# A change to a kernel

A Trainium2 kernel in Tile. Each change is traced through the code before it is run; then its result is given, and at the end why.

## The inputs

From the reference program:

~~~python
D_MODEL = 2048
BATCH = 1
SEQ = 256
DEPTH = 1
MEM_LEN = 256
EPS = 1e-6
DN_HEADS = 8
DN_DK = 128
DN_DV = 128
DN_CONV = 4
DN_CHUNK = 64
SWA_HEADS = 8
SWA_KV_HEADS = 2
SWA_DH = 64
WINDOW = 128
SB_HEADS = 4
SB_DH = 128
SB_BLOCK = 128
X_HEADS = 4
X_DH = 128
D_FF = 4096
FFN_CONV = 3
N_BRANCH = 3
DN_QK_WIDTH = DN_HEADS * DN_DK
DN_WIDTH = DN_HEADS * DN_DV
SWA_WIDTH = SWA_HEADS * SWA_DH
SWA_KV_WIDTH = SWA_KV_HEADS * SWA_DH
SB_WIDTH = SB_HEADS * SB_DH
X_WIDTH = X_HEADS * X_DH
IN_SIZES = (2 * DN_QK_WIDTH + DN_WIDTH, DN_WIDTH, DN_HEADS, DN_HEADS, SWA_WIDTH, 2 * SWA_KV_WIDTH, 3 * SB_WIDTH, N_BRANCH * D_MODEL)
IN_COLS = sum(IN_SIZES)
N_MIXERS = 3
N_HEADS = 16
HEAD_DIM = D_MODEL // N_HEADS
D_FF_2 = 4 * D_MODEL
CONV_WIDTH = 31
MOBA_BLOCK = 256
MOBA_TOPK = 3
MOBA_Q_CHUNK = 16
FOX_Q_BLOCK = 128
NORM_EPS = 1e-6
NEG_INF = -1e30
LAYER_MIXERS = tuple(i % N_MIXERS for i in range(DEPTH))
N_CONV = LAYER_MIXERS.count(0)
N_MOBA = LAYER_MIXERS.count(1)
def setup_inputs(seed=0):
    out = dict(first_inputs(seed))
    for name, value in second_inputs(seed + 1).items():
        if name != "x":
            out[name + "_2"] = value
    return out
def setup_inputs(seed=0):
    import zlib
    import numpy as np
    out = dict(_drawn_inputs(seed))
    spreads = {}
    factors = {'norm_mix': 3.388,
     'dn_norm': 8.0,
     'swa_sinks': 29.897,
     'norm_xattn': 8.0,
     'norm_mem': 8.0,
     'norm_ffn': 3.843,
     'norm1_g_2': 4.765,
     'norm2_g_2': 3.184,
     'conv_b_in_2': 4.668,
     'conv_ln_g_2': 4.112,
     'conv_ln_b_2': 4.734,
     'conv_b_out_2': 3.021,
     'conv_dw_b_2': 7.448}
    for name, (base, spread) in spreads.items():
        noise = np.random.default_rng([zlib.crc32(name.encode()), seed]).standard_normal(out[name].shape)
        drawn = base * np.exp(spread * noise) if base else spread * noise
        out[name] = jnp.asarray(drawn.astype(out[name].dtype))
    for name, factor in factors.items():
        out[name] = (out[name] * factor).astype(out[name].dtype)
    return out
~~~

## The kernel

This version passes the check below. Parts that the changes do not touch are left out, as marked.

~~~python
import math
from contextlib import ExitStack
import numpy as np
import concourse.bass as bass
import concourse.tile as tile
from concourse import mybir
F32 = mybir.dt.float32
F32R = mybir.dt.float32r
AF = mybir.ActivationFunctionType
ALU = mybir.AluOpType
AX = mybir.AxisListType
PSUM = bass.MemoryType.PSUM
D = 2048
T = 256
EPS = 1e-6
SWA_ORDER = [0, 4, 1, 5, 2, 6, 3, 7]
PAR = {}
_at = 0
for _n, _c in [
    ("nxat", 16), ("nmem", 16), ("nffn", 16), ("nfin", 16), ("dnconv", 96), ("dnnorm", 1),
    ("ffnconv", 192), ("n1", 16), ("n2", 16), ("b_in", 32), ("dww", 496), ("dwb", 16), ("lng", 16),
    ("lnb", 16), ("bout", 16), ("modb", 96), ("c", 16), ("alog", 8), ("dtb", 8), ("sinks", 8),
# ... lines 23 to 25 left out
NPAR = _at
CST = {}
# ... lines 28 to 31 left out
NCST = _at
# ... lines 33 to 40 left out
def shape_constants():
    a = np.zeros((128, NCST), np.float32)
    b = np.zeros((128, NCS1), np.float32)
    def put(arr, table, name, val):
        o, c = table[name]
        arr[:, o : o + c] = np.asarray(val, np.float32).reshape(128, c)
# ... lines 47 to 54 left out
    put(a, CST, "fold", np.tile(np.eye(32), (4, 1)))
# ... lines 56 to 59 left out
    for l in range(5):
        s = 1 << l
        lvl[:, l] = (r // (2 * s) == c // (2 * s)) & ((r // s) % 2 == 0) & ((c // s) % 2 == 1)
    put(b, CS1, "lvl", lvl)
    put(b, CS1, "causal", (c >= r) * 128.0 ** -0.5)
    big = 1e30
    q = p[:, None]
    d0 = q - p[None, :]
    put(b, CS1, "dist0", np.where(d0 >= 0, d0, big))
    d1 = q + 128 - np.arange(256)[None, :]
    put(b, CS1, "dist1", np.where((d1 >= 0) & (d1 < 128), d1, big))
    diag = np.where(p[:, None] < p[None, :], 0.0, -big)
    put(b, CS1, "negm", np.concatenate([diag, np.zeros((128, 128)), diag], 1))
    put(b, CS1, "rtri", p[:, None] >= p[None, :])
    return a, b
def build(tc, I, out, dbg=None, stop=None):
    nc = tc.nc
    V, A, G, PE, SY = nc.vector, nc.scalar, nc.gpsimd, nc.tensor, nc.sync
    MUL, ADD, SUB, MAX, MIN = ALU.mult, ALU.add, ALU.subtract, ALU.max, ALU.min
    dbg = dbg or {}
    root = ExitStack()
    def open_pool(name, bufs=1, space=None, stack=root, reuse=True):
        kw = dict(name=name, bufs=bufs)
        if space is not None:
            kw["space"] = space
        elif reuse:
            kw["reuse_waits"] = "tile"
        return stack.enter_context(tc.tile_pool(**kw))
    def dump(name, ap):
        if name in dbg:
            SY.dma_start(dbg[name], ap)
    def f(ap):
        return ap.bitcast(F32)
    def bc(ap, n):
        return ap.unsqueeze(1).to_broadcast([ap.shape[0], n, ap.shape[1]])
    def bcl(ap, n):
        return ap.unsqueeze(2).to_broadcast([ap.shape[0], ap.shape[1], n])
    cp = open_pool("cp")
    ring = open_pool("ring")
    pp = open_pool("pp", space=PSUM)
    sm1 = ExitStack()
    pmain = open_pool("pmain", space=PSUM, stack=sm1)
    par = cp.tile([128, NPAR], F32, name="par")
    cst = cp.tile([128, NCST], F32, name="cst")
    def P(name, i=0, n=1):
        o = PAR[name][0] + i
        return par[:, o : o + n]
    def C0(name):
        o, c = CST[name]
        return cst[:, o : o + c]
    ident, ones = C0("ident"), C0("ones")
    ones_r = cp.tile([128, 128], F32R, name="ones_r")
    K_EPS, K_LNS, K_LNH = (C0("k")[:, i : i + 1] for i in range(3))
    XA = cp.tile([128, 2, 16, 258], F32R, name="XA")
    H = cp.tile([128, 16, 256], F32, name="H")
    def rstd_tile(name):
        return cp.tile([128, 256], F32, name=name, tag="rstd", bufs=2)
    def side(name, shape=(128, 512)):
        return pp.tile(list(shape), F32, name=name, tag="side", bufs=3)
    def main(name):
        return pmain.tile([128, 2, 256], F32, name=name, tag="main", bufs=3)
    def att(name):
        return pmain.tile([128, 512], F32, name=name, tag="att", bufs=2)
    class Stream:
        def __init__(self):
            self.n, self.early, self.then = 0, {}, {}
        def ahead(self, ap):
            self.early[self.key(ap)] = self.sub(ap)
        def key(self, ap):
            return ap.tensor.name, ap.offset
        def sub(self, ap):
            if self.key(ap) in self.early:
                return self.early.pop(self.key(ap))
            i = self.n
            self.n += 1
            raw = ring.tile([128, 4, 256], F32, name=f"raw{i}", tag="raw", bufs=RAW)
            self.load = SY.dma_start(raw.rearrange("p a b -> p (a b)"), ap)
            hi = ring.tile([128, 4, 256], F32R, name=f"whi{i}", tag="whi", bufs=HI)
            lo = ring.tile([128, 4, 256], F32R, name=f"wlo{i}", tag="wlo", bufs=LO)
            A.copy(hi, raw)
            V.tensor_tensor(lo, raw, f(hi), op=SUB)
            self.then.pop(i, lambda: None)()
            return hi, lo
    RAW, HI, LO = 4, 3, 3
    W = Stream()
    def unit(ps, w, subs, X, kt0=0, n=256, wide=True):
        one = ps.shape[2] <= 256
        if wide and not one:
            for si, s in enumerate(subs):
                hi, lo = W.sub(w[s])
                for q in range(4):
                    kt = kt0 + si * 4 + q
                    both = X(slice(0, 2), kt)[:, :, :256]
                    for j in range(2):
                        wh, wl = hi[:, q, j * 128 : j * 128 + 128], lo[:, q, j * 128 : j * 128 + 128]
                        PE.matmul(ps[:, j].rearrange("p (a b) -> p a b", a=2), wh, both, start=si == 0 and q == 0, stop=False)
                        PE.matmul(ps[:, j, :256], wl, both[:, 0], start=False, stop=si == len(subs) - 1 and q == 3)
            U = W.spare(f"wide{W.n}")
            A.copy(U, ps[:, :, 256:])
            V.tensor_tensor(ps[:, :, :256], ps[:, :, :256], U, op=ADD)
            return
        for si, s in enumerate(subs):
            hi, lo = W.sub(w[s])
            for q in range(4):
                kt = kt0 + si * 4 + q
                st = si == 0 and q == 0
                sp = si == len(subs) - 1 and q == 3
                xh, xl = X(0, kt)[:, :n], X(1, kt)[:, :n]
                for j in range(2):
                    wh, wl = hi[:, q, j * 128 : j * 128 + 128], lo[:, q, j * 128 : j * 128 + 128]
                    PE.matmul(ps[:, j, :n], wh, xh, start=st and not (one and j), stop=False)
                    PE.matmul(ps[:, j, :n], wh, xl, start=False, stop=False)
                    PE.matmul(ps[:, j, :n], wl, xh, start=False, stop=sp and (j == 1 or not one))
    def unit_tok(ps, w, subs, X):
        for si, s in enumerate(subs):
            hi, lo = W.sub(w[s])
            for q in range(4):
                kt = si * 4 + q
                st, sp = kt == 0, kt == len(subs) * 4 - 1
                for t in range(2):
                    xh, xl = (X(i, kt)[:, t * 128 : t * 128 + 128] for i in range(2))
                    PE.matmul(ps[:, t, :256], xh, hi[:, q], start=st and t == 0, stop=False)
                    PE.matmul(ps[:, t, :256], xh, lo[:, q], start=False, stop=False)
                    PE.matmul(ps[:, t, :256], xl, hi[:, q], start=False, stop=sp and t == 1)
    def of(t):
        return lambda i, kt: t[:, i, kt, :]
    def split_scaled(dst, kt, src, g):
        A.activation(dst[:, 0, kt, :256], src, AF.Copy, scale=g)
        V.scalar_tensor_tensor(dst[:, 1, kt, :256], src, g, f(dst[:, 0, kt, :256]), op0=MUL, op1=SUB)
    class Stats:
        def __init__(self, pool, name, tag="sacc", sqtag="ssq", engine=None, bufs=2):
            self.pool, self.name, self.n, self.sqtag, self.engine = pool, name, 0, sqtag, engine
            self.bufs = bufs
            self.acc = pool.tile([128, 2, 256], F32, name=name + "_acc", tag=tag, bufs=1)
        def add(self, src, scale=None):
            if self.n == 0:
                sq = self.acc
            else:
                sq = self.pool.tile([128, 2, 256], F32, name=f"{self.name}_sq{self.n}", tag=self.sqtag, bufs=self.bufs)
            if self.engine is not None:
                self.engine.tensor_tensor(sq, src, src, op=MUL)
            elif scale is None:
                A.activation(sq, src, AF.Square)
            else:
                for j in range(2):
                    A.activation(sq[:, j], src[:, j], AF.Square, scale=scale[j])
            if self.n:
                G.tensor_tensor(self.acc, self.acc, sq, op=ADD)
            self.n += 1
        def total(self):
            ps = side(self.name + "_ps")
            hi = self.pool.tile([128, 2, 256], F32R, name=self.name + "_hi", tag=self.sqtag, bufs=self.bufs)
            lo = self.pool.tile([128, 2, 256], F32R, name=self.name + "_lo", tag=self.sqtag, bufs=self.bufs)
            A.copy(hi, self.acc)
            V.tensor_tensor(lo, self.acc, f(hi), op=SUB)
            for i in range(4):
                PE.matmul(ps[:, :256], ones_r, (hi, lo)[i // 2][:, i % 2], start=i == 0, stop=i == 3)
            return ps[:, :256]
        def token_columns(self, dst):
            ps = side(self.name + "_pc")
            for t in range(2):
                for j in range(2):
                    PE.matmul(ps[:, t : t + 1], self.acc[:, j, t * 128 : t * 128 + 128], ones[:, :1], start=j == 0, stop=j == 1)
            self.rsqrt(dst, ps[:, :2], 1.0 / D)
        def rsqrt(self, dst, src, scale):
            A.activation(dst, src, AF.Ln, bias=K_EPS, scale=scale)
            A.activation(dst, dst, AF.Exp, scale=-0.5)
        def rstd(self, dst):
            self.rsqrt(dst, self.total(), 1.0 / D)
            return dst
    s1 = ExitStack()
    p1 = open_pool("p1", stack=s1)
    p1b = open_pool("p1b", stack=s1)
    cs1 = p1b.tile([128, NCS1], F32, name="cs1")
    nmix = p1.tile([128, 16], F32, name="nmix")
    def C1(name):
        o, c = CS1[name]
        return cs1[:, o : o + c]
    A.preload_act_table_set("natural_log_exp_and_others")
    wi = I["w_in"]
    stx = Stats(p1, "stx", "X", "sil", G, 3)
    SY.dma_start(nmix, I["nmix"])
    rx = rstd_tile("rx")
    rxt = p1.tile([128, 2], F32, name="rxt")
    def load_x(i):
        hb = H[:, 2 * i : 2 * i + 2, :]
        SY.dma_start(hb, I["xT"][:, 2 * i : 2 * i + 2, :])
        for kt in (2 * i, 2 * i + 1):
            split_scaled(XA, kt, H[:, kt, :], nmix[:, kt : kt + 1])
    def rest():
        load_x(7)
        W.ahead(wi[17][0])
        with tc.issue_after(W.load.ins):
            SY.dma_start(cst, I["cst"])
            A.copy(ones_r, ones)
            SY.dma_start(par, I["par"])
        for i in range(8):
            stx.add(H[:, 2 * i : 2 * i + 2, :])
        stx.rstd(rx)
        stx.token_columns(rxt)
    for i in range(7):
        load_x(i)
        if i % 2 and i < 6:
            W.ahead(wi[16][i // 2])
    W.then[3] = rest
    XAf = of(XA)
    Y = H
    def scaled(dst, ps, r):
        V.tensor_tensor(dst, ps[:, :, :256], bc(r, 2), op=MUL)
    def log_exp_next():
        tc.keep_in_program_order(A.preload_act_table_set("natural_log_exp_and_others"))
    def sigmoid_into(dst, x):
        A.activation(dst, x, AF.Exp, scale=-1.0)
        V.tensor_scalar(dst, dst, 3e38, None, op0=MIN)
        A.activation(dst, dst, AF.Ln, bias=1.0)
        A.activation(dst, dst, AF.Exp, scale=-1.0)
    def silu_into(dst, x, y, name):
        e = p1.tile([128, 2, 256], F32, name=name + "_e", tag="sil", bufs=3)
        sigmoid_into(e, x)
        V.tensor_tensor(dst, x, e, op=MUL)
    def dn_unit(u, blocks, dst, name):
        ps = main(name)
        unit(ps, wi[u], range(4), XAf)
        U = p1.tile([128, 2, 259], F32, name=name + "_u", tag="cu", bufs=2)
        G.memset(U[:, :, 0:3], 0.0)
        scaled(U[:, :, 3:259], ps, rx)
        acc = p1.tile([128, 2, 256], F32, name=name + "_a", tag="ca", bufs=2)
        more = p1.tile([128, 2, 256], F32, name=name + "_m", tag="sil", bufs=3)
        for j, b in enumerate(blocks):
            A.activation(acc[:, j], U[:, j, 0:256], AF.Copy, scale=P("dnconv", b * 4))
            A.activation(more[:, j], U[:, j, 1:257], AF.Copy, scale=P("dnconv", b * 4 + 1))
        G.tensor_tensor(acc, acc, more, op=ADD)
        for j, b in enumerate(blocks):
            for w in range(2, 4):
                V.scalar_tensor_tensor(acc[:, j], U[:, j, w : w + 256], P("dnconv", b * 4 + w), acc[:, j], op0=MUL, op1=ADD)
        silu_into(dst, acc, None, name)
    def column_sums(ps, src, hi, lo):
        A.copy(hi, src)
        G.tensor_tensor(lo, src, f(hi), op=SUB)
        PE.matmul(ps, ones_r, hi, start=True, stop=False)
        PE.matmul(ps, ones_r, lo, start=False, stop=True)
    def unit_length(q, name):
        flat = q.rearrange("p w c -> p (w c)")
        sq = p1.tile([128, 512], F32, name=name + "_s", tag="sil", bufs=3)
        hi = p1.tile([128, 512], F32R, name=name + "_h", tag="sil", bufs=3)
        lo = p1.tile([128, 512], F32R, name=name + "_l", tag="ca", bufs=2)
        G.tensor_tensor(sq, flat, flat, op=MUL)
        ps = side(name)
        column_sums(ps, sq, hi, lo)
        rs = p1.tile([128, 512], F32, name=name + "_r", tag="sil", bufs=3)
        A.activation(rs, ps, AF.Ln, bias=K_EPS)
        A.activation(rs, rs, AF.Exp, scale=-0.5)
        V.tensor_tensor(flat, flat, rs, op=MUL)
    def dn_project(gr, fill=iter(())):
        qk = p1.tile([128, 4, 2, 256], F32, name=f"qk{gr}", tag="qk", bufs=2)
        v = p1.tile([128, 4, 256], F32, name=f"v{gr}", tag="v", bufs=2)
# ... lines 316 to 327 left out
    def dn_core(gr, qk, v):
        n_ = f"g{gr}"
        hs = slice(4 * gr, 4 * gr + 4)
        def tmp(name, shape, tag, bufs=1, dtype=F32):
            return p1.tile(list(shape), dtype, name=name + n_, tag=tag, bufs=bufs)
        GB = []
# ... lines 334 to 344 left out
        E = tmp("E", (128, 2, 4, 128), "E")
        ET = tmp("ET", (128, 2, 4, 128), "ET")
        V.tensor_scalar(E, D1, 0.0, None, op0=MAX)
        V.tensor_scalar(ET, D1, 0.0, None, op0=MIN)
# ... lines 349 to 383 left out
        X = tmp("X", (128, 8, 128), "X")
        VV = tmp("VV", (128, 8, 128), "VV")
# ... lines 386 to 418 left out
            def tiles(name):
                return [side(f"{name}{c}{o.start}{n_}")[o].rearrange("p (m c) -> p m c", m=512 // c)[:, :8] for o in ups]
# ... lines 421 to 425 left out
            for o, pr in zip(ups, tiles("py")):
# ... lines 427 to 437 left out
        ps = side("wt" + n_)
# ... lines 439 to 442 left out
        S = tmp("S", (128, 4, 128), "kbg")
        for t in range(2):
# ... lines 445 to 448 left out
            for h in range(4):
                PE.matmul(pr[:, h], VV[:, t * 4 + h], vb[:, t, h], start=True, stop=t == 0)
                if t:
                    PE.matmul(pr[:, h], qk[:, h, 1, cs], S[:, h], start=False, stop=True)
            V.tensor_copy(vn, pr)
            ps = side(f"po{t}{n_}")
            po = ps.rearrange("p (h i) -> p h i", h=4)
            for h in range(4):
                if t:
                    PE.matmul(po[:, h], S[:, h], qk[:, h, 0, cs], start=True, stop=False)
                PE.matmul(po[:, h], vn[:, h], ET8[:, t * 4 + h], start=t == 0, stop=True)
            A.copy(v[:, :, cs], po)
# ... lines 461 to 467 left out
    def dn_finish(gr, v):
        n_ = f"f{gr}"
        hs = slice(4 * gr, 4 * gr + 4)
        def tmp(name, shape, tag, dtype=F32):
            return p1.tile(list(shape), dtype, name=name + n_, tag=tag)
        rs = tmp("ors", (128, 4, 256), "t4")
        sq = tmp("osq", (128, 4, 256), "kbg")
        hi = tmp("osqh", (128, 4, 256), "kdec", F32R)
        lo = tmp("osql", (128, 4, 256), "vb", F32R)
        G.tensor_tensor(sq, v, v, op=MUL)
        for i in range(2):
            ps = side(f"on{i}{n_}")
            column_sums(ps, *(x[:, 2 * i : 2 * i + 2].rearrange("p a b -> p (a b)") for x in (sq, hi, lo)))
            r2 = rs[:, 2 * i : 2 * i + 2].rearrange("p a b -> p (a b)")
            A.activation(r2, ps, AF.Ln, bias=K_EPS, scale=1.0 / 128)
# ... lines 483 to 485 left out
    def z_units():
        for i in range(4):
            ps = main(f"z{i}")
            unit(ps, wi[12 + i], range(4), XAf)
            U = p1.tile([128, 2, 256], F32, name=f"z{i}_u", tag="ca", bufs=2)
            scaled(U, ps, rx)
            silu_into(Y[:, 2 * i : 2 * i + 2], U, None, f"z{i}")
    sixw = p1b.tile([128, 6, 256], F32, name="swa6", tag="six", bufs=2)
    for i in range(3):
        ps = main(f"swa{i}")
        unit(ps, wi[16 + i], range(4), XAf)
        if i == 1:
# ... lines 498 to 503 left out
    def swa_attention():
        six = sixw
        vtok = p1b.tile([128, 2, 128], F32, name="swavt")
        ps = att("swavtp")
# ... lines 508 to 510 left out
        for t in range(2):
            nk = 128 * (t + 1)
            dist = C1(f"dist{t}")
            for u in range(2):
                n_ = f"{t}{u}"
                pu = slice(64 * u, 64 * u + 64)
                s = p1b.tile([128, 4, 256], F32, name="s" + n_, tag="sw", bufs=3)
# ... lines 518 to 525 left out
                mx = p1b.tile([128, 4, 4], F32, name="mx" + n_, tag="mx", bufs=2)
# ... lines 527 to 538 left out
                pT = p1b.tile([128, 2, 4, 128], F32, name="pT" + n_, tag="sw", bufs=3)
# ... lines 540 to 550 left out
    def sb_units(hh):
        six = p1b.tile([128, 6, 256], F32, name=f"sb6{hh}", tag="six", bufs=2)
        for i in range(2):
            ps = main(f"sbqk{hh}{i}")
            unit(ps, wi[19 + 2 * hh + i], range(4), XAf)
            scaled(six[:, 2 * i : 2 * i + 2], ps, rx)
        ps = main(f"sbv{hh}")
        unit_tok(ps, wi[23 + hh], range(4), XAf)
        for t in range(2):
            A.activation(six[:, 4 + t], ps[:, t, :256], AF.Copy, scale=rxt[:, t : t + 1])
        return six
    def sb_attention(hh):
        six = sb_units(hh)
        for i in range(2):
# ... lines 565 to 569 left out
            zt = p1b.tile([128, 2, 384], F32, name="zt" + n_, tag="sw", bufs=3)
# ... lines 571 to 577 left out
            ps = att("sr" + n_)
            PE.matmul(ps[:, 0:384], C1("rtri"), e, start=True, stop=False)
            PE.matmul(ps[:, 128:256], ones, e[:, 256:384], start=False, stop=True)
            V.tensor_tensor(zm, zm, ps[:, :384], op=SUB)
            A.activation(zm, zm, AF.Exp)
            yield
            ps = att("so" + n_)
            PE.matmul(ps[:, 0:256], six[:, 4, i * 128 : i * 128 + 128], zm[:, 0:256], start=True, stop=False)
            PE.matmul(ps[:, 128:256], six[:, 5, i * 128 : i * 128 + 128], zm[:, 256:384], start=False, stop=True)
            A.copy(Y[:, 12 + 2 * hh + i], ps[:, :256])
            yield
    def weave(*chains):
        chains = list(chains)
        while chains:
            chains = [c for c in chains if next(c, c) is not c]
    def chain(*parts):
        for p in parts:
            yield from p
    pab = main("pab")
    for si in range(2):
        hi, lo = (w.rearrange("p a b -> p (a b)").rearrange("p (k m) -> p k m", m=128) for w in W.sub(I["w_ab"][si]))
        for q in range(8):
            kt = si * 8 + q
            xh, xl = XA[:, 0, kt, :256], XA[:, 1, kt, :256]
            PE.matmul(pab[:, 0], hi[:, q], xh, start=kt == 0, stop=False)
            PE.matmul(pab[:, 0], hi[:, q], xl, start=False, stop=False)
            PE.matmul(pab[:, 0], lo[:, q], xh, start=False, stop=kt == 15)
    abT = p1.tile([16, 256], F32, name="abT", tag="D1")
    V.tensor_tensor(abT, pab[:16, 0], rx[:16], op=MUL)
# ... lines 607 to 609 left out
    ab = p1.tile([128, 2, 16], F32, name="ab")
    V.tensor_copy(ab.rearrange("p a b -> p (a b)"), pat[:, :32])
    sm = p1.tile([128, 10, 16], F32, name="sm")
    def S16(i):
        return sm[:, i].rearrange("p (t h) -> p t h", t=2)
    g_, be, gc, egc, kdc, bec = (S16(i) for i in range(6))
    t0, t1 = S16(6), S16(7)
    V.tensor_tensor(t0, ab[:, :, 0:8], bc(P("dtb", 0, 8), 2), op=ADD)
    V.scalar_tensor_tensor(t1, t0, -1.0, t0, op0=MUL, op1=MIN)
    A.activation(t1, t1, AF.Exp)
    A.activation(t1, t1, AF.Ln, bias=1.0)
    V.scalar_tensor_tensor(t0, t0, 0.0, t1, op0=MAX, op1=ADD)
    ea = p1.tile([128, 8], F32, name="ea")
    A.activation(ea, P("alog", 0, 8), AF.Exp)
    V.scalar_tensor_tensor(g_, t0, -1.0, bc(ea, 2), op0=MUL, op1=MUL)
    A.activation(be, ab[:, :, 8:16], AF.Exp, scale=-1.0)
    V.tensor_scalar(be, be, 1.0, None, op0=ADD)
    V.reciprocal(be, be)
    pg = side("pg")
    gflat = sm[:, 0]
    PE.matmul(pg[:, 0:16], C1("tri"), gflat, start=True, stop=True)
    PE.matmul(pg[:, 16:32], ones, gflat, start=True, stop=True)
    V.tensor_copy(sm[:, 2], pg[:, 0:16])
    A.activation(sm[:, 3], sm[:, 2], AF.Exp)
    V.tensor_tensor(sm[:, 4], pg[:, 16:32], sm[:, 2], op=SUB)
    A.activation(sm[:, 4], sm[:, 4], AF.Exp)
    V.tensor_tensor(sm[:, 5], sm[:, 1], sm[:, 3], op=MUL)
    dump("gc", gc)
    dump("be", be)
    qk0, v0 = dn_project(0, swa_attention())
    core0 = dn_core(0, qk0, v0)
    for _ in range(3):
        next(core0, None)
    qk1, v1 = dn_project(1, core0)
    weave(core0)
    weave(dn_core(1, qk1, v1), chain(*(sb_attention(hh) for hh in range(2))))
    z_units()
    dn_finish(0, v0)
    dn_finish(1, v1)
    dump("Y", Y)
    s1.close()
    if stop == "mix":
        sm1.close()
        root.close()
        return
    late = open_pool("late")
    def operand(name):
        stack = ExitStack()
        return open_pool(name, stack=stack).tile([128, 2, 16, 256], F32R, name=name), stack
    XC, sC = operand("XC")
    XB, sB = operand("XB")
    XBf, XCf = of(XB), of(XC)
    mod = late.tile([128, 96], F32, name="mod")
    cs = late.tile([128, 16], F32, name="cs")
    def ev(name):
        return late.tile([128, 2, 256], F32, name=name, tag="ev", bufs=7)
    W.spare = ev
    def gemv():
        sigmoid_into(cs, P("c", 0, 16))
        V.tensor_tensor(cs, cs, P("c", 0, 16), op=MUL)
        for gi in range(12):
            acc = [late.tile([128, 1024], F32, name=f"macc{gi}_{i}", tag=f"macc{i}") for i in range(2)]
            for kt in range(16):
                raw = late.tile([128, 1024], F32, name=f"mw{gi}_{kt}", tag="mw", bufs=3)
                SY.dma_start(raw, I["mod_w"][kt * 128 : kt * 128 + 128, gi * 1024 : gi * 1024 + 1024])
                ck = cs[:, kt : kt + 1]
                if kt == 0:
                    V.tensor_scalar(acc[0], raw, ck, None, op0=MUL)
                elif kt == 1:
                    A.activation(acc[1], raw, AF.Copy, scale=ck)
                elif kt % 2 == 0:
                    V.scalar_tensor_tensor(acc[0], raw, ck, acc[0], op0=MUL, op1=ADD)
                else:
                    A.activation(raw, raw, AF.Copy, scale=ck)
                    G.tensor_tensor(acc[1], acc[1], raw, op=ADD)
                if kt < 15:
                    yield
            G.tensor_tensor(acc[0], acc[0], acc[1], op=ADD)
            V.transpose(acc[1], acc[0])
            part = late.tile([128, 32], F32, name=f"mpart{gi}", tag="mpart", bufs=2)
            V.tensor_reduce(part, acc[1].rearrange("p (a b) -> p a b", b=32), axis=AX.X, op=ADD)
            ps = side(f"mod{gi}")
            for b in range(4):
                PE.matmul(ps[32 * b : 32 * b + 32, :8], C0("fold"), part[:, b : 32 : 4], start=True, stop=True)
            V.tensor_tensor(mod[:, gi * 8 : gi * 8 + 8], ps[:, :8], P("modb", gi * 8, 8), op=ADD)
            yield
    modulation = gemv()
    def tick(n):
        for _ in range(n):
            next(modulation, None)
    def split_plain(dst, src, scale=None):
        A.activation(dst(0), src, AF.Copy, scale=1.0 if scale is None else scale)
        if scale is None:
            V.tensor_tensor(dst(1), src, f(dst(0)), op=SUB)
        else:
            V.scalar_tensor_tensor(dst(1), src, scale, f(dst(0)), op0=MUL, op1=SUB)
    def blocks(t, lo, hi):
        return lambda i: t[:, i, lo:hi, :256]
    for i in range(4):
        split_plain(blocks(XC, 4 * i, 4 * i + 4), Y[:, 4 * i : 4 * i + 4])
    G.dma_start(H, I["xT"])
    def gates(n):
        th = []
        for i in range(3):
            ps = main(f"gate{n}_{i}")
            unit(ps, wi[25 + 3 * n + i], range(4), XAf)
            U = ev(f"gu{n}_{i}")
            scaled(U, ps, rx)
            if n < NEXP:
                sigmoid_into(U, U)
            else:
                A.activation(U, U, AF.Tanh, scale=0.5)
                if n == 7 and i == 2:
                    log_exp_next()
            th.append(U)
            if n:
                tick(2)
        return th
    NEXP = 2
    ahead = gates(0)
    for n in range(8):
        th = ahead
        if n < 7:
            ahead = gates(n + 1)
        for i, (subs, kt0) in enumerate((((0, 1), 0), ((2,), 8), ((3,), 12))):
            ps = main(f"br{n}_{i}")
            unit(ps, I["w_br"][n], subs, XCf, kt0)
            if n < NEXP:
                V.tensor_tensor(th[i], th[i], ps, op=MUL)
            else:
                V.scalar_tensor_tensor(th[i], th[i], 1.0, ps, op0=ADD, op1=MUL)
        G.tensor_tensor(th[0], th[0], th[1], op=ADD)
        G.tensor_tensor(th[0], th[0], th[2], op=ADD)
        split_plain(blocks(XB, 2 * n, 2 * n + 2), th[0], None if n < NEXP else 0.5)
        tick(2)
    def residual(ps, n, gains, gi, stats):
        hb = H[:, 2 * n : 2 * n + 2, :]
        V.tensor_tensor(hb, hb, ps[:, :, :256], op=ADD)
        for j in range(2):
            kt = 2 * n + j
            split_scaled(XA, kt, H[:, kt, :], gains[:, gi + kt : gi + kt + 1])
        stats.add(hb)
    st1 = Stats(late, "st1")
    for n in range(8):
        ps = main(f"wo{n}")
        unit(ps, I["w_o"][n], range(4), XBf)
        residual(ps, n, par, PAR["nxat"][0], st1)
        tick(2)
    dump("h1", H)
    if stop == "wo":
        sB.close()
        sC.close()
        sm1.close()
        root.close()
        return
    stm = Stats(late, "stm", "sacc2")
    for i in range(8):
        mt = ev(f"mem{i}")
        G.dma_start(mt, I["memT"][:, 2 * i : 2 * i + 2, :])
        for j in range(2):
            kt = 2 * i + j
            split_scaled(XC, kt, mt[:, j], P("nmem", kt))
        stm.add(mt)
    sB.close()
    sx = ExitStack()
    px = open_pool("px", stack=sx)
    rm = px.tile([128, 256], F32, name="rm")
    rmt = px.tile([128, 2], F32, name="rmt")
    stm.rstd(rm)
    stm.token_columns(rmt)
    r1 = st1.rstd(rstd_tile("r1"))
    kT = px.tile([128, 4, 256], F32, name="xkT")
    xv = px.tile([128, 2, 512], F32, name="xv")
    xq = px.tile([128, 4, 256], F32, name="xq")
    xy = px.tile([128, 2, 4, 256], F32R, name="xy")
    for i in range(2):
        ps = main(f"xk{i}")
        unit(ps, I["w_xkv"][i], range(4), XCf)
        scaled(kT[:, 2 * i : 2 * i + 2], ps, rm)
    for i in range(2):
        ps = main(f"xq{i}")
        unit(ps, I["w_xq"][i], range(4), XAf)
        V.scalar_tensor_tensor(xq[:, 2 * i : 2 * i + 2], ps[:, :, :256], 128.0 ** -0.5, bc(r1, 2), op0=MUL, op1=MUL)
    pts = []
    for t in range(2):
        p = px.tile([128, 4, 256], F32, name=f"xp{t}", tag="xp", bufs=2)
        mx = px.tile([128, 2, 4], F32, name=f"xmx{t}", tag="xmx", bufs=2)
        m, den = mx[:, 0], mx[:, 1]
        for i in range(2):
            ps = side(f"xs{t}{i}")
            pr = ps.rearrange("p (h i) -> p h i", h=2)
            for j in range(2):
                PE.matmul(pr[:, j], xq[:, 2 * i + j, t * 128 : t * 128 + 128], kT[:, 2 * i + j], start=True, stop=True)
            m2 = m[:, 2 * i : 2 * i + 2]
            V.tensor_reduce(m2, pr, axis=AX.X, op=MAX)
            V.tensor_scalar(m2, m2, -1.0, None, op0=MUL)
            for j in range(2):
                h = 2 * i + j
                A.activation(p[:, h], pr[:, j], AF.Exp, bias=m[:, h : h + 1], accum_out=den[:, h : h + 1])
        V.reciprocal(den, den)
        V.tensor_tensor(p, p, bcl(den, 256), op=MUL)
        pts.append(p)
    for i in range(2):
        ps = main(f"xv{i}")
        unit_tok(ps, I["w_xkv"][2 + i], range(4), XCf)
        for t in range(2):
            A.activation(xv[:, t, i * 256 : i * 256 + 256], ps[:, t, :256], AF.Copy, scale=rmt[:, t : t + 1])
    for t in range(2):
        pT = px.tile([128, 2, 4, 128], F32, name=f"xpT{t}", tag="xpT")
        for kb in range(2):
            ps = side(f"xpt{t}{kb}")
            pr = ps.rearrange("p (h i) -> p h i", h=4)
            for h in range(4):
                PE.transpose(pr[:, h], pts[t][:, h, kb * 128 : kb * 128 + 128], ident)
            V.tensor_copy(pT[:, kb], pr)
        ps = side(f"xo{t}")
        pr = ps.rearrange("p (h i) -> p h i", h=4)
        for h in range(4):
            for kb in range(2):
                PE.matmul(pr[:, h], xv[:, kb, h * 128 : h * 128 + 128], pT[:, kb, h], start=kb == 0, stop=kb == 1)
        A.copy(xy[:, 0, :, t * 128 : t * 128 + 128], pr)
        V.tensor_tensor(xy[:, 1, :, t * 128 : t * 128 + 128], pr, f(xy[:, 0, :, t * 128 : t * 128 + 128]), op=SUB)
    st2 = Stats(late, "st2")
    for n in range(8):
        ps = main(f"wxo{n}")
        unit(ps, I["w_xo"][n], [0], of(xy))
        residual(ps, n, par, PAR["nffn"][0], st2)
    sx.close()
    dump("h2", H)
    if stop == "xo":
        sC.close()
        sm1.close()
        root.close()
        return
    sm1.close()
    pmain2 = open_pool("pmain2", space=PSUM)
    def main(name):
        return pmain2.tile([128, 2, 512], F32, name=name, tag="main", bufs=2)
    XB, sB = operand("XB2")
    sf = ExitStack()
    pf = open_pool("pf", stack=sf)
    r2 = st2.rstd(rstd_tile("r2"))
    def hid(i, kt):
        return XB[:, i, kt, :] if kt < 16 else XC[:, i, kt - 16, :]
    for n in range(32):
        ps = main(f"up{n}")
        unit(ps, I["w_up"][n], range(4), XAf)
        U = pf.tile([128, 2, 258], F32, name=f"fu{n}", tag="fu", bufs=2)
        G.memset(U[:, :, 0:2], 0.0)
        scaled(U[:, :, 2:258], ps, r2)
        acc = ev(f"fa{n}")
        for j in range(2):
            w = 3 * (32 * j + n)
            A.activation(acc[:, j], U[:, j, 0:256], AF.Copy, scale=P("ffnconv", w))
            for k in range(1, 3):
                V.scalar_tensor_tensor(acc[:, j], U[:, j, k : k + 256], P("ffnconv", w + k), acc[:, j], op0=MUL, op1=ADD)
        A.activation(acc[:, 0], acc[:, 0], AF.Silu)
        if n == 31:
            log_exp_next()
        V.tensor_tensor(acc[:, 0], acc[:, 0], acc[:, 1], op=MUL)
        split_plain(lambda i: hid(i, n), acc[:, 0])
        tick(2)
    sf.close()
    ge = late.tile([128, 4, 16], F32, name="ge")
    g1e, g2e, og, bo = (ge[:, i] for i in range(4))
    V.tensor_tensor(g1e, P("nfin", 0, 16), P("n1", 0, 16), op=MUL)
    V.scalar_tensor_tensor(g1e, mod[:, 16:32], 1.0, g1e, op0=ADD, op1=MUL)
    st3 = Stats(late, "st3")
    st4 = Stats(late, "st4", "sacc2")
    for n in range(8):
        ps = main(f"dn{n}")
        unit(ps, I["w_down"][n], range(8), hid)
        residual(ps, n, g1e, 0, st3)
        st4.add(H[:, 2 * n : 2 * n + 2, :], [P("nfin", 2 * n + j) for j in range(2)])
        tick(8)
    sB.close()
    sC.close()
    dump("h3", H)
    dump("mod", mod)
    if stop == "ffn":
        root.close()
        return
    def put_shift(sh):
        A.copy(XA[:, 0, :, 256], sh)
        V.tensor_tensor(XA[:, 1, :, 256], sh, f(XA[:, 0, :, 256]), op=SUB)
    G.memset(f(XA[:, :, :, 257]), 0.0)
    put_shift(mod[:, 0:16])
    XB, sB = operand("XB3")
    XBf = of(XB)
    sv = ExitStack()
    pv = open_pool("pv", stack=sv)
    VO = pv.tile([128, 16, 2, 129], F32, name="VO")
    G.memset(VO[:, :, :, 128], 1.0)
    def half(ap):
        return ap.rearrange("p (t c) -> p t c", t=2)
    rr = None
    def vt(name, tag, n=2, bufs=2):
        return pv.tile([128, n, 256], F32, name=name, tag=tag, bufs=bufs)
    r3 = rstd_tile("r3")
    ra = pv.tile([128, 256], F32, name="ra")
    la = pv.tile([128, 4, 256], F32, name="la")
    npiv, piv, sd, nmr = (la[:, i] for i in range(4))
    LNP = 4
    st3.rstd(r3)
    t4 = st4.total()
    V.tensor_tensor(ra, r3, r3, op=MUL)
    V.scalar_tensor_tensor(ra, t4, 1.0 / D, ra, op0=MUL, op1=MUL)
    A.activation(ra, ra, AF.Ln, bias=K_EPS)
    A.activation(ra, ra, AF.Exp, scale=-0.5)
    V.tensor_tensor(ra, ra, r3, op=MUL)
    pln, gram = side("pln")[:, :256], side("gram")[:, :258].rearrange("p (t c) -> p t c", t=2)
    for n in range(16):
        ps = main(f"ci{n}")
        unit(ps, I["cw_in"][n], range(4), XAf, n=258, wide=False)
        bcol = pv.tile([128, 2], F32, name=f"cb{n}", tag="cb", bufs=2)
        o = PAR["b_in"][0] + n
        V.tensor_tensor(bcol, ps[:, :, 256], par[:, o : o + 17 : 16], op=ADD)
        U = vt(f"cu{n}", "cu")
        scaled(U, ps, ra)
        A.activation(U[:, 1], U[:, 1], AF.Sigmoid, bias=bcol[:, 1:2])
        if n == 15:
            log_exp_next()
        Q = pv.tile([128, 286], F32, name=f"cq{n}", tag="cq", bufs=2)
        G.memset(Q[:, 0:30], 0.0)
        V.scalar_tensor_tensor(Q[:, 30:286], U[:, 0], bcol[:, 0:1], U[:, 1], op0=ADD, op1=MUL)
        o, w = VO[:, n, :, :128], PAR["dww"][0] + 31 * n
        NP, NE = (16, 1) if n < 13 else ((14, 4), (9, 9), (6, 14))[n - 13]
        pa = vt(f"pa{n}", "pa", 1)[:, 0]
        A.activation(pa, Q[:, 0:256], AF.Identity, scale=par[:, w : w + 1], bias=P("dwb", n))
        for k in range(1, NP):
            pt = vt(f"pt{n}_{k}", "pt", 1, 3)[:, 0]
            A.activation(pt, Q[:, k : k + 256], AF.Copy, scale=par[:, w + k : w + k + 1])
            G.tensor_tensor(pa, pa, pt, op=ADD)
        if NE:
            pe = side(f"pe{n}")[:, :256]
            for k in range(31 - NE, 31):
                dg = pv.tile([128, 128], F32, name=f"dg{n}_{k}", tag="dg", bufs=8)
                A.activation(dg, ident, AF.Copy, scale=par[:, w + k : w + k + 1])
                PE.matmul(pe, dg, Q[:, k : k + 256], start=k == 31 - NE, stop=k == 30)
        for k in range(NP, 31 - NE):
            qk, wk = half(Q[:, k : k + 256]), par[:, w + k : w + k + 1]
            if k > NP:
                V.scalar_tensor_tensor(o, qk, wk, o, op0=MUL, op1=ADD)
            elif n < LNP:
                V.tensor_scalar(o, qk, wk, None, op0=MUL)
            else:
                V.scalar_tensor_tensor(o, qk, wk, half(npiv), op0=MUL, op1=ADD)
        if NE:
            V.tensor_tensor(pa, pa, pe, op=ADD)
        (V if NE else G).tensor_tensor(o, o, half(pa), op=ADD)
        todo = [n]
        if n < LNP:
# ... lines 962 to 966 left out
        for b in todo:
# ... lines 968 to 970 left out
            for t in range(2):
                PE.matmul(gram[:, t], o[:, t], VO[:, b, t], start=b == 0 and t == 0, stop=b == 15 and t == 1)
    ps = side("lnsum")
    with tc.manual_schedule(engines={mybir.EngineType.DVE, mybir.EngineType.Activation, mybir.EngineType.Pool}):
        V.tensor_tensor(half(la[:, 0]), bc(ident, 2), bcl(gram[:, :, 128], 128), op=MUL)
        V.tensor_tensor(half(la[:, 1]), gram[:, :, :128], bc(ident, 2), op=MUL)
        PE.matmul(ps[:, 0:256], ones, la[:, 0], start=True, stop=False)
        PE.matmul(ps[:, 256:512], ones, la[:, 1], start=False, stop=True)
        V.tensor_scalar(nmr, ps[:, 0:256], -1.0 / D, None, op0=MUL)
        V.tensor_tensor(piv, nmr, nmr, op=MUL)
# ... lines 981 to 984 left out
        V.tensor_tensor(nmr, nmr, sd, op=MUL)
# ... lines 986 to 1002 left out
    before = ln_end
    for n in range(8):
        ps = main(f"co{n}")
        unit(ps, I["cw_out"][n], range(4), XBf, wide=n > 1)
        U = ev(f"cy{n}")
# ... lines 1008 to 1014 left out
        before = V.tensor_tensor(hb, hb, U, op=ADD)
# ... lines 1016 to 1019 left out
        tick(2)
    sv.close()
    dump("h4", H)
    if stop == "conv":
        sB.close()
        root.close()
        return
    XC, sC = operand("XC2")
    sm_ = ExitStack()
    pm = open_pool("pm", stack=sm_)
    r5 = st5.rstd(rstd_tile("r5"))
    for half in range(2):
        for n in range(16):
            ps = main(f"m1_{half}_{n}")
            unit(ps, I["w1"][16 * half + n], range(4), XAf, n=258, wide=False)
            bcol = pm.tile([128, 2], F32, name=f"mb{half}_{n}", tag="mb", bufs=2)
            for j in range(2):
                V.tensor_copy(bcol[:, j : j + 1], ps[:, j, 256:257])
            U = ev(f"mu{half}_{n}")
# ... lines 1039 to 1047 left out
        for n in range(8):
            ps = main(f"m2_{half}_{n}")
            unit(ps, I["w2"][n], range(8 * half, 8 * half + 8), hid, wide=n < 7 or not half)
            for j in range(2):
                kt = 2 * n + j
                V.scalar_tensor_tensor(H[:, kt], ps[:, j, :256], og[:, kt : kt + 1], H[:, kt], op0=MUL, op1=ADD)
            if half:
                SY.dma_start(out[:, 2 * n : 2 * n + 2, :], H[:, 2 * n : 2 * n + 2, :])
    sm_.close()
    sC.close()
    sB.close()
    root.close()
def pack(inp):
    g = {k: np.asarray(v) for k, v in inp.items()}
    def units(w, nsub=None):
        k, n = w.shape
        w = w.reshape(k // 512, 4, 128, n // 256, 256).transpose(3, 0, 2, 1, 4)
        return np.ascontiguousarray(w).reshape(n // 256, k // 512, 128, 1024)
    def fm(v):
        v = v.reshape(v.shape[:-1] + (-1, 128))
        return np.moveaxis(v, (-1, -2), (0, 1))
    w_in = g["w_in"][0]
# ... lines 1070 to 1124 left out
def kernel(**inputs):
    import concourse.bacc as bacc
    from concourse.bass_utils import run_bass_kernel_spmd
    nc = bacc.Bacc("TRN2", target_bir_lowering=False, num_devices=1)
    arrays = pack(inputs)
    I = {k: nc.dram_tensor(k, v.shape, F32, kind="ExternalInput").ap() for k, v in arrays.items()}
    out = nc.dram_tensor("out", (128, 16, 256), F32, kind="ExternalOutput").ap()
    with tile.TileContext(nc, schedule_with_timeline_sim=True) as tc:
        build(tc, I, out)
    r = run_bass_kernel_spmd(nc, [arrays], core_ids=[0])
    got = np.asarray(r.results[0]["out"])
    return np.ascontiguousarray(got.transpose(2, 1, 0).reshape(1, 256, 2048))
~~~

## The check

Each version is built for the chip and then run in the instruction-level simulator with its race detector on. The run must end, and the outputs must be finite and agree with the reference within bounds. A version can fail by a data race, a semaphore race, a deadlock, NaN or inf, wrong values, a read of memory that it has not written, or a refusal by the build. The simulator fills memory that was never written with NaN and refuses most reads of bytes that still belong to an earlier tile. Tile gives a tile its slot at its first write; tiles of one tag take their slots in the order in which the code first writes them, while other ready work may be reordered; a deadlock over slots is found when the kernel is built.

## Change 1, to the kernel above

~~~diff
--- before.py
+++ after.py
@@ -171,6 +171,7 @@
                     PE.matmul(ps[:, j, :n], wh, xl, start=False, stop=False)
                     PE.matmul(ps[:, j, :n], wl, xh, start=False, stop=sp and (j == 1 or not one))
     def unit_tok(ps, w, subs, X):
+        one = ps.shape[2] <= 256
         for si, s in enumerate(subs):
             hi, lo = W.sub(w[s])
             for q in range(4):
@@ -178,9 +179,9 @@
                 st, sp = kt == 0, kt == len(subs) * 4 - 1
                 for t in range(2):
                     xh, xl = (X(i, kt)[:, t * 128 : t * 128 + 128] for i in range(2))
-                    PE.matmul(ps[:, t, :256], xh, hi[:, q], start=st and t == 0, stop=False)
+                    PE.matmul(ps[:, t, :256], xh, hi[:, q], start=st and not (one and t), stop=False)
                     PE.matmul(ps[:, t, :256], xh, lo[:, q], start=False, stop=False)
-                    PE.matmul(ps[:, t, :256], xl, hi[:, q], start=False, stop=sp and t == 1)
+                    PE.matmul(ps[:, t, :256], xl, hi[:, q], start=False, stop=sp and (t == 1 or not one))
     def of(t):
         return lambda i, kt: t[:, i, kt, :]
     def split_scaled(dst, kt, src, g):
@@ -726,6 +727,10 @@
                 tick(2)
         return th
     NEXP = 2
+    sm1.close()
+    pmain2 = open_pool("pmain2", space=PSUM)
+    def main(name):
+        return pmain2.tile([128, 2, 512], F32, name=name, tag="main", bufs=2)
     ahead = gates(0)
     for n in range(8):
         th = ahead
@@ -735,9 +740,9 @@
             ps = main(f"br{n}_{i}")
             unit(ps, I["w_br"][n], subs, XCf, kt0)
             if n < NEXP:
-                V.tensor_tensor(th[i], th[i], ps, op=MUL)
+                V.tensor_tensor(th[i], th[i], ps[:, :, :256], op=MUL)
             else:
-                V.scalar_tensor_tensor(th[i], th[i], 1.0, ps, op0=ADD, op1=MUL)
+                V.scalar_tensor_tensor(th[i], th[i], 1.0, ps[:, :, :256], op0=ADD, op1=MUL)
         G.tensor_tensor(th[0], th[0], th[1], op=ADD)
         G.tensor_tensor(th[0], th[0], th[2], op=ADD)
         split_plain(blocks(XB, 2 * n, 2 * n + 2), th[0], None if n < NEXP else 0.5)
@@ -759,7 +764,6 @@
     if stop == "wo":
         sB.close()
         sC.close()
-        sm1.close()
         root.close()
         return
     stm = Stats(late, "stm", "sacc2")
@@ -838,13 +842,8 @@
     dump("h2", H)
     if stop == "xo":
         sC.close()
-        sm1.close()
         root.close()
         return
-    sm1.close()
-    pmain2 = open_pool("pmain2", space=PSUM)
-    def main(name):
-        return pmain2.tile([128, 2, 512], F32, name=name, tag="main", bufs=2)
     XB, sB = operand("XB2")
     sf = ExitStack()
     pf = open_pool("pf", stack=sf)
~~~

### Trace

1. Hunks in order.
 - `unit_tok`: adds `one = ps.shape[2] <= 256`; the start flag for t=1 and the stop flag for t=0 now depend on it.
 - Before `ahead = gates(0)`: closes `sm1` (pool pmain, tags main and att), opens `pmain2`, and rebinds `main` to `[128, 2, 512]`, bufs=2.
 - Branch loop: the PSUM operand becomes `ps[:, :, :256]`.
 - "wo" and "xo" exits: `sm1.close()` goes.
 - Before `XB2`: the old close, pool and `main` go.

2. `unit_tok` with the old tile (`sb_units`): shape[2]=256, so one=True. At kt=0, t=0 gives start=True; t=1 gives `not (True and 1)`=False. At kt=15, stop is True only for t=1. These are the old flags.

3. `unit_tok` with the new tile (`xv`): one=False. Each `ps[:, t]` is 512 fp32 = 2048 bytes, one bank. At kt=0 both t start; at kt=15 both stop. The Trainium skill's PSUM page limits a first matmul's clearing to its own bank, so bank 1 needs its own start and now has one. The middle trip kt=7 accumulates in both banks. The reader takes `ps[:, t, :256]`, which was written.

4. PSUM space: side is 3 banks, pmain was 3+2=5, in all 8. Now side 3 + pmain2 2×2=4, in all 7 of 8. It fits.

5. Could an old main or att tile still be needed after the close? The last main users are the z units, each read by `scaled(U, ps, rx)`; att tiles end in `A.copy(Y[...], ps[:, :256])`. All precede `s1.close()` in code. The gemv generator, still running, uses `side`. Tile derives waits for the reused banks from those accesses, and no old tile is named again.

6. Pool order: `sm1` now closes with late, XC and XB open, all SBUF. Among PSUM pools pmain is the topmost above pp, so the PSUM order holds. `sB.close()` now runs with pmain2 open, but that is another memory; the SBUF order XC, XB, then px over XB is unaltered. Root closes pmain2.

7. Which path do the moved units take? `one` is False and `wide` defaults True, so gates, br, wo, xk, xq and wxo enter the wide branch. It needs `W.spare`; `W.spare = ev` is set before `gates`. `main` is one local of `build`, so `gates` sees the new binding at its call.

8. Wide operands: `X(slice(0, 2), kt)[:, :, :256]` gives [128,2,256] from XA (258 wide), XC, XB and xy. N is 512, one bank. Columns 0:256 get wh·xh + wl·xh; 256:512 get wh·xl; `A.copy(U, ps[:, :, 256:])` and the V add join them. These are the three old products. The add has one PSUM input and writes F32. For br, kt0=8 with one sub covers kt 8..11, kt0=12 covers 12..15; wxo covers 0..3. Start is at si=0, q=0 in each bank, whatever kt0 is.

9. Do the added wide tiles exhaust tag ev, bufs=7? gates(0) leaves 3 gu tiles. In gates(1) the third unit holds 3+2 plus its U = 6; gu1_2 makes at most 7. In br0_0, six th tiles plus U = 7. br0_1's U waits for br0_0's U, whose last reader is the V add, independent of later ev tiles. Middle trip n=4: gates(5) starts with th(4) and perhaps th(3) live, 6, and one U. gu5_0 waits for that U or for th(3), which ends at `split_plain`, earlier in code. At n=7 only 3 th and one U remain.

10. That count needs a slot to be any free one. Strict rotation would give the ninth tile gu0_0's slot and stall; but Tile allocates slots from the free pool, so U takes a slot that an earlier U left. No cycle.

11. Main with bufs=2: each ps of the moved units is read out by `scaled`, the th product, the xq product, `residual` or the xv copies before its successor but one is written; none is held across units. Waits run back in code order only.

12. Shapes: `th[i]` is [128,2,256], matching `ps[:, :, :256]`; without the slice it would be 512. `scaled`, `residual` and xq already slice. mem tiles in ev are used one after another.

13. ACT work added is a Copy; the Trainium skill's ScalarE page lists copy in every table set, so the Tanh and Ln phases stay valid.

14. Left-out lines of the attentions use the old pool before the close and are not altered. The riskiest access is the wide U beside six live gates, closed by seven slots exactly. No fault was found; the forecast is that it passes, with slot pressure as the residual risk.

Verdict before the run: it passes the check (chance of passing: 86 in 100).

### Result

The version passed the check.

## Why change 1 passed

A near version read memory that it had not written, or went out of bounds:

~~~text
RuntimeError: Attempt to read data for psum tensor xv0_9467 (id: 243) accessed memory that's potentially conflicting with
  - xq0_9245 (line 732, 
~~~

From that version to this one:

~~~diff
--- before.py
+++ after.py
@@ -172,4 +172,5 @@
                     PE.matmul(ps[:, j, :n], wl, xh, start=False, stop=sp and (j == 1 or not one))
     def unit_tok(ps, w, subs, X):
+        one = ps.shape[2] <= 256
         for si, s in enumerate(subs):
             hi, lo = W.sub(w[s])
@@ -179,7 +180,7 @@
                 for t in range(2):
                     xh, xl = (X(i, kt)[:, t * 128 : t * 128 + 128] for i in range(2))
-                    PE.matmul(ps[:, t, :256], xh, hi[:, q], start=st and t == 0, stop=False)
+                    PE.matmul(ps[:, t, :256], xh, hi[:, q], start=st and not (one and t), stop=False)
                     PE.matmul(ps[:, t, :256], xh, lo[:, q], start=False, stop=False)
-                    PE.matmul(ps[:, t, :256], xl, hi[:, q], start=False, stop=sp and t == 1)
+                    PE.matmul(ps[:, t, :256], xl, hi[:, q], start=False, stop=sp and (t == 1 or not one))
     def of(t):
         return lambda i, kt: t[:, i, kt, :]
~~~

The place most easily broken is `unit_tok`, which fills the tile for `xv`. Under the new `main`, `[128, 2, 512]` in fp32, `ps[:, 0]` and `ps[:, 1]` are 2048 bytes each, so each is a PSUM bank of its own. Under the old `[128, 2, 256]` both shared one bank, and a single start at t=0 served both.

The Trainium skill's PSUM page states the deciding rule: a first matmul clears the written-bits of its own bank only, and a matmul without that flag adds wherever a bit is still set. The line that keeps this right is `start=st and not (one and t)`: with shape[2]=512, `one` is False and both banks are started; with 256, t=1 stays unstarted as before. The stop flag follows suit.

The near version kept `start=st and t == 0`, so the second bank of `xv0` was never started. Its run was refused on reading `xv0`, with `xq0`, an earlier tile of tag main, named as conflicting; likely the bytes of `ps[:, 1]` still counted as that tile's. Two slots rotating over xk0, xk1, xq0, xq1, xv0 give xv0 the slot of xq0. `sb_units` runs before `sm1.close()` on the one-bank tile, so the old flags were right there.

On a chip. No chip run of this version is shown, and a pass in the simulator leaves that open.

The trace in hindsight. The forecast was right, and step 3 decided it: both banks are started at kt=0 and stopped at kt=15. Step 2 rightly keeps the old flags for `sb_units`.

Step 11 holds: in the code each ps is read out before the next unit's ps is written, and two slots let the next unit's matmuls fill the other slot while that read is pending. Step 5 is false in calling the gemv generator "still running" at the close: it has only been created there, and its first `tick` comes in `gates(1)`. The conclusion stands, because the generator uses `side` alone.

Step 10 rests on Tile taking slots from a free pool, which the printed code does not show; the build's success settles that no slot deadlock arises with seven ev slots. The pass also settles the early close of `sm1`. Steps 5 and 14 touch left-out attention lines.

To carry over. When a PSUM tile is widened so that its halves fall in separate banks, check every matmul helper that writes it, the token-major one included, for a start flag in each bank.
